# A change to a kernel

A Trainium2 kernel in Tile for eight cores. Each change is traced through the code before it is run; then its result is given, and at the end why.

## The inputs

From the reference program:

~~~python
D_MODEL = 2048
BATCH = 1
SEQ = 256
DEPTH = 1
GRID_W = 64
CTX_LEN = 256
N_MIXERS = 4
ALPHA = (2.0 * DEPTH) ** 0.25
BETA = (8.0 * DEPTH) ** -0.25
Q_BLOCK = 128
ROPE_THETA = 10000.0
LN_EPS = 1e-6
RMS_EPS = 1e-6
N_MOD = 6
HEAD_DIM = 128
GQA_HEADS = D_MODEL // HEAD_DIM
GQA_KV_HEADS = GQA_HEADS // 4
GQA_GROUP = GQA_HEADS // GQA_KV_HEADS
GQA_QKV = (GQA_HEADS + 2 * GQA_KV_HEADS) * HEAD_DIM
DIFF_HEADS = D_MODEL // (2 * HEAD_DIM)
POOL_WINDOWS = (2, 4, 8, 16)
POOL_GROUP = D_MODEL // len(POOL_WINDOWS)
N_GROUPS = 4
EXPERTS_PER_GROUP = 4
N_EXPERTS = N_GROUPS * EXPERTS_PER_GROUP
TOP_K = 2
EXPERT_FF = 3 * D_MODEL // 8
kernel_name = "hybrid_interleaved_diffusion_trunk"
_drawn_inputs = setup_float32
def setup_float32(seed: int = 0) -> dict:
    key = jax.random.key(0)
    ks = iter(jax.random.split(key, 32))
    d, L = D_MODEL, DEPTH
    nA, nB, nC, nD = _n_uses(0), _n_uses(1), _n_uses(2), _n_uses(3)
    def nrm(shape, std):
        return jax.random.normal(next(ks), shape, jnp.float32) * std
    return {
        'x': nrm((BATCH, SEQ, d), 1.0),
        'c': nrm((BATCH, d), 1.0),
        'ctx': nrm((BATCH, CTX_LEN, d), 1.0),
        'c_ctx': nrm((d,), 1.0),
        'mod_w': nrm((L, d, N_MOD * d), 0.5 * d ** -0.5),
        'mod_b': nrm((L, N_MOD * d), 0.02),
        'ln_g': 1.0 + nrm((L, 2, d), 0.05),
        'ln_b': nrm((L, 2, d), 0.02),
        'rt_grp_w': nrm((L, d, N_GROUPS), d ** -0.5),
        'rt_grp_b': nrm((L, N_GROUPS), 0.01),
        'rt_exp_w': nrm((L, d, N_EXPERTS), d ** -0.5),
        'rt_exp_b': nrm((L, N_EXPERTS), 0.01),
        'ex_w_gate': nrm((L, N_EXPERTS, d, EXPERT_FF), d ** -0.5),
        'ex_w_up': nrm((L, N_EXPERTS, d, EXPERT_FF), d ** -0.5),
        'ex_w_down': nrm((L, N_EXPERTS, EXPERT_FF, d), BETA * EXPERT_FF ** -0.5),
        'conv_in_w': nrm((nA, d, 3 * d), d ** -0.5),
        'conv_w': nrm((nA, 3, d), 3 ** -0.5),
        'conv_out_w': nrm((nA, d, d), BETA * d ** -0.5),
        'pool_w': nrm((nB, len(POOL_WINDOWS), POOL_GROUP, POOL_GROUP), BETA * POOL_GROUP ** -0.5),
        'pool_scale': 1.0 + nrm((nB, d), 0.1),
        'gqa_qkv_w': nrm((nC, d, GQA_QKV), d ** -0.5),
        'gqa_qk_norm': 1.0 + nrm((nC, 2, HEAD_DIM), 0.05),
        'gqa_out_w': nrm((nC, GQA_HEADS * HEAD_DIM, d), BETA * d ** -0.5),
        'diff_qkv_w': nrm((nD, d, 3 * d), d ** -0.5),
        'diff_lambda': nrm((nD, 4, HEAD_DIM), 0.1),
        'diff_subln': 1.0 + nrm((nD, 2 * HEAD_DIM), 0.05),
        'diff_out_w': nrm((nD, d, d), BETA * d ** -0.5),
    }
def setup_float32(seed=0):
    import zlib
    import numpy as np
    out = dict(_drawn_inputs(seed))
    spreads = {}
    factors = {'mod_b': 3.306, 'rt_grp_b': 64.0, 'rt_exp_b': 46.954}
    for name, (base, spread) in spreads.items():
        noise = np.random.default_rng([zlib.crc32(name.encode()), seed]).standard_normal(out[name].shape)
        drawn = base * np.exp(spread * noise) if base else spread * noise
        out[name] = __import__('jax').numpy.asarray(drawn.astype(out[name].dtype))
    for name, factor in factors.items():
        out[name] = (out[name] * factor).astype(out[name].dtype)
    return out
def setup_inputs():
    return {k: jnp.asarray(v).astype(jnp.bfloat16) for k, v in setup_float32(0).items()}
~~~

## The kernel

This version passes the check below. Parts that the changes do not touch are left out, as marked.

~~~python
from concourse import bass, mybir
from concourse.libnrt import PhysicalAddress, get_dma_mask_from_physical, logical_to_physical_core_id
ALPHA = 2.0 ** 0.25
EPS = 1e-6
ACT = mybir.ActivationFunctionType
ALU = mybir.AluOpType
AX = mybir.AxisListType
BF = mybir.dt.bfloat16
F32 = mybir.dt.float32
U32 = mybir.dt.uint32
CORES = ("core_a", "core_b", "hbm")
G = [list(range(8))]
KB = 1024
E = mybir.EngineType
ENG = (E.PE, E.DVE, E.Activation, E.Pool, E.SP)
def input_shard_spec():
    return {
        "c": (None, CORES),
        "mod_w": (None, CORES, None),
        "conv_w": (None, None, CORES),
        "conv_out_w": (None, CORES, None),
        "ex_w_gate": (None, CORES, None, None),
        "ex_w_up": (None, CORES, None, None),
        "ex_w_down": (None, CORES, None, None),
    }
def kernel(tc, ins, outs):
# ... lines 27 to 33 left out
    ):
        last = []
        def follow(d, before):
            tc.add_manual_dep(
                d.ins,
                before.ins.name,
                mybir.DependencyInfo(mybir.DependencyClass.Sync, mybir.DependencyReason.DATA),
                reason="pace",
            )
        def load(dst, src, after=(None, None)):
            n = dst.shape[1] // 2
            for h in range(2):
                d = nc.sync.dma_start(out=dst[:, h * n : (h + 1) * n], in_=src[:, h * n : (h + 1) * n])
                if len(last) >= 3:
                    follow(d, last[-3])
                if after[h] is not None:
                    follow(d, after[h])
                last.append(d)
        def at(name, shape, dt, kb):
            return big.tile(shape, dt, name=name, offset=int(kb * KB))
        allp_a = sb.tile([128, 8, 32], F32, name="allp_a")
        allp_b = sb.tile([128, 8, 32], F32, name="allp_b")
        allp_d = sb.tile([128, 8, 16], F32, name="allp_d")
        allp_c = sb.tile([128, 8, 16], F32, name="allp_c")
        recvb = sb.tile([128, 8, 16, 32], BF, name="recvb")
        h2a = sb.tile([128, 8, 512], BF, name="h2a")
        comba = sb.tile([128, 2, 16], F32, name="comba")
        hgy = sb.tile([128, 8, 512], BF, name="hgy")
        send = sb.tile([128, 8, 16, 32], BF, name="send")
# ... lines 63 to 80 left out
        wg, wu, wd = {}, {}, {}
# ... lines 82 to 87 left out
        diag_g = at("diag_g", [128, 16, 128], BF, 72)
        Rr = at("Rr", [128, 2048], BF, 76)
        yg0 = at("yg0", [128, 2048], BF, 80)
        yg1 = [at(f"yg1_{i}", [128, 512], BF, 84 + i) for i in range(2)]
        acts = [at(f"act{f}", [128, 128], BF, 86 + 0.25 * f) for f in range(6)]
        rows1 = sb.tile([128, 128], BF, name="rows1")
        rows2 = sb.tile([128, 128], BF, name="rows2")
# ... lines 95 to 103 left out
        rtb = sb.tile([1, 20], BF, name="rtb")
# ... lines 105 to 109 left out
        pid_sp = nc.sync.partition_id()
        def load_win(i):
            load(
                win[i][:],
                ins["conv_in_w"][0, :, bass.ds(pid_sp * 256 + i * 2048, 256)].rearrange("(a p) f -> p a f", p=128),
            )
        def load_mod(i, after=(None, None)):
            load(mrest[i][:], ins["mod_w"][0, :, i * 2048 : (i + 1) * 2048].rearrange("(a p) f -> p a f", p=128), after)
        def load_g(e, f, after=(None, None)):
            load(wg[e, f][:], ins["ex_w_gate"][0, e, :, f * 256 : (f + 1) * 256].rearrange("(a p) f -> p a f", p=128), after)
        def load_u(e, f, after=(None, None)):
            load(wu[e, f][:], ins["ex_w_up"][0, e, :, f * 256 : (f + 1) * 256].rearrange("(a p) f -> p a f", p=128), after)
        def load_gu(e, f, after=(None, None)):
            load_g(e, f, after)
            load_u(e, f)
        def load_d(e, q):
            load(wd[e, q][:], ins["ex_w_down"][0, e, :, q * 512 : (q + 1) * 512].rearrange("(a p) f -> p a f", p=128))
# ... lines 127 to 132 left out
        ident = sb.tile([128, 128], BF, name="ident")
        upper = sb.tile([128, 128], BF, name="upper")
        ones = sb.tile([128, 128], BF, name="ones")
# ... lines 136 to 142 left out
        dmask = sb.tile([128, 32], F32, name="dmask")
        nc.vector.tensor_reduce(out=dmask[:], in_=ident[:].rearrange("p (q t) -> p t q", q=4), axis=AX.X, op=ALU.add)
        mean_w = sb.tile([128, 128], BF, name="mean_w")
        nc.vector.memset(mean_w[:], 1.0 / 2048)
        iota = sb.tile([128, 128], F32, name="iota")
        nc.gpsimd.iota(iota[:], pattern=[[1, 128]], base=0, channel_multiplier=0, allow_small_or_imprecise_dtypes=True)
        epst = sb.tile([128, 1], F32, name="epst")
        nc.gpsimd.memset(epst[:], EPS / ALPHA**2)
        junk = sb.tile([128, 4], F32, name="junk")
        pid_v = nc.vector.partition_id()
        pt = psp.tile([128, 128], BF, name="pt", tag="p0")
        nc.tensor.transpose(pt[:], rows1[:], ident[:])
        cols1 = sb.tile([128, 128], F32, name="cols1")
        nc.vector.tensor_copy(cols1[:], pt[:])
        s_act = sb.tile([128, 2], BF, name="s_act")
        nc.scalar.activation(s_act[:], cols1[:, 96:98], ACT.Silu)
        pt2 = psp.tile([128, 128], BF, name="pt2", tag="p1")
        nc.tensor.transpose(pt2[:], rows2[:], ident[:])
        cols2 = sb.tile([128, 128], F32, name="cols2")
        nc.vector.tensor_copy(cols2[:], pt2[:])
        g1, g2, b1, b2 = (cols2[:, 16 * i : 16 * i + 16] for i in range(4))
        with tc.collective(
            replica_groups=G,
            shared_outs=[allp_a[:], allp_b[:], allp_c[:], allp_d[:], recvb[:], h2a[:], comba[:], hgy[:]],
            sems=14,
        ) as cc:
            sems = list(cc.sems)
            def warm(after, n, rhs):
                pw = psp.tile([128, 512], F32, name=f"pw{len(warmed)}", tag="p0")
                warmed.append(0)
                for i in range(n):
                    mm = nc.tensor.matmul(pw[:], lhsT=ident[:], rhs=rhs, start=True, stop=True)
                    if i == 0 and after is not None:
                        follow(mm, after)
            warmed = []
            def gemv(ps, col, lhs):
                for a in range(2):
                    nc.tensor.matmul(ps[:, col : col + 1], lhsT=lhs(a), rhs=s_act[:, a : a + 1], start=(a == 0), stop=(a == 1))
            def scatter(src, dst, d0, d1):
                recv = sems.pop()
                inc = cc.remote_dma_broadcast_einops(
                    dst[:, :, d0:d1, :].rearrange("p r d t -> p r (d t)"),
                    src[:, :, d0:d1, :].rearrange("p r d t -> p r (d t)"),
                    remote_sem=recv,
                    rearrange="R p S f -> S p R f",
                )
                return recv, inc
            def send_mod(ps, n, name, allp):
                part = sb.tile([128, n], F32, name=f"part_{name}")
                nc.vector.tensor_copy(part[:], ps)
                recv = sems.pop()
                inc = cc.remote_dma_broadcast_einops(allp[:], part[:], remote_sem=recv, repeat="R p f -> S p R f")
                return recv, inc
            def recv_mod(h, n, name, bias, allp):
                res = sb.tile([128, n], F32, name=f"mod_{name}")
                cc.wait_inc(*h, acquire=[allp[:]])
                nc.vector.tensor_reduce(out=res[:], in_=allp[:].rearrange("p r f -> p f r"), axis=AX.X, op=ALU.add)
                nc.vector.tensor_tensor(out=res[:], in0=res[:], in1=bias, op=ALU.add)
                return res
            pm = psp.tile([128, 32], F32, name="pm", tag="p2")
# ... lines 203 to 205 left out
            rtw = sb.tile([128, 20, 16], BF, name="rtw")
            prt = psp.tile([128, 20, 16], BF, name="prt", tag="p6")
# ... lines 208 to 212 left out
            def transpose_x(t, k):
                px = psp.tile([128, 4, 128], BF, name=f"px{t}{k}", tag=f"p{3 + k}")
                for j in range(4):
                    d = 4 * k + j
                    nc.tensor.transpose(px[:, j, :], x_sb[:, t, d * 128 : (d + 1) * 128], ident[:])
                dst = xTv[:, 4 * k : 4 * k + 4, t * 128 : (t + 1) * 128]
                if k % 2:
                    nc.vector.tensor_copy(dst, px[:])
                else:
                    nc.scalar.copy(dst, px[:])
            for t in range(2):
                for k in range(4):
                    transpose_x(t, k)
                    if (t, k) == (1, 1):
                        mod01 = recv_mod(ha, 32, "a", cols1[:, 0:32], allp_a)
                        sc1 = sb.tile([128, 16], F32, name="sc1")
# ... lines 229 to 241 left out
            for n, i in enumerate((1, 2, 0)):
                for h in range(2):
                    pc = psp.tile([128, 256], F32, name=f"pc{i}{h}", tag=f"p{2 * n + h}")
# ... lines 245 to 248 left out
                    if n == 1 and h == 0:
                        pm2 = psp.tile([128, 16], F32, name="pm2", tag="p7")
# ... lines 251 to 269 left out
            for k in range(8):
                po = psp.tile([128, 2, 256], F32, name=f"po{k}", tag=f"p{k % 7}")
# ... lines 272 to 290 left out
            pm34 = psp.tile([128, 32], F32, name="pm34", tag="p7")
# ... lines 292 to 294 left out
            hb = send_mod(pm34[:], 32, "b", allp_b)
            load_g(0, 0, gate)
            load_u(0, 0)
            nc.scalar.activation(junk[:, 0:1], epst[:], ACT.Sqrt)
            lgx = sb.tile([32, 16], F32, name="lgx")
            nc.gpsimd.memset(lgx[:], -3.0e38)
            wAB = at("wAB", [128, 16, 41], F32, 66)
            ones_f = sb.tile([128, 32], F32, name="ones_f")
            nc.gpsimd.memset(ones_f[:], 1.0)
            nc.gpsimd.memset(wAB[:], 1.0 / 2048)
            def bc_t(v):
                return v.unsqueeze(2).broadcast_to([128, 16, 32])
            def bc_d(v):
                return v.unsqueeze(1).broadcast_to([128, 16, 32])
            pst = psp.tile([128, 64], F32, name="pst", tag="p1")
            pyt = [psp.tile([128, 256], F32, name=f"pyt{h}", tag=f"p{2 + h}") for h in range(2)]
            plg = psp.tile([32, 21], F32, name="plg", tag="p6")
            pz = [psp.tile([128, 256], F32, name=f"pz1{h}", tag=("p0", "p5")[h]) for h in range(2)]
            for h in range(2):
                sl = slice(8 * h, 8 * h + 8)
                cc.wait_inc(*h_o[h], acquire=[recvb[:, :, sl, :]])
                nc.tensor.matmul(pz[h][:], lhsT=ident[:], rhs=xo[:, sl, :].rearrange("p d t -> p (d t)"), start=True, stop=False)
                for r in range(8):
# ... lines 318 to 335 left out
            A2 = sb.tile([128, 16], F32, name="A2")
            B2 = sb.tile([128, 16], F32, name="B2")
# ... lines 338 to 343 left out
            psa = psp.tile([32, 41], F32, name="psa", tag="p7")
# ... lines 345 to 351 left out
            mu = sb.tile([128, 32], F32, name="mu")
            var = sb.tile([128, 32], F32, name="var")
            rs1 = sb.tile([128, 1], F32, name="rs1")
            nmc = sb.tile([128, 2], F32, name="nmc")
            stdm = sb.tile([128, 32], F32, name="stdm")
# ... lines 357 to 368 left out
            h2t = at("h2t", [128, 512], BF, 1)
            nc.vector.tensor_scalar(h2t[:, 0:256], pyt[0][:], nmc[:, 0:1], rs1[:], ALU.add, ALU.mult)
            gate = nc.scalar.activation(h2t[:, 256:512], pyt[1][:], ACT.Identity, bias=nmc[:, 1:2], scale=rs1[:])
            load_g(0, 1, (gate, None))
            nc.scalar.activation(junk[:, 1:2], epst[:], ACT.Silu)
            recv = sems.pop()
            inc = 0
            h2q = h2t[:].rearrange_multi_partition("(k l) f -> k l f", k=8)
            inc = cc.remote_dma_broadcast_einops(h2a[:], h2q, remote_sem=recv, repeat="R k l f -> S (R l) k f")
            h_h2a = recv, inc
            pr = sb.tile([32, 20], F32, name="pr")
            sab = sb.tile([32, 41], F32, name="sab")
            nc.vector.tensor_copy(sab[:], psa[:])
            nmu = sb.tile([32, 1], F32, name="nmu")
# ... lines 383 to 385 left out
            mx = sb.tile([32, 8], F32, name="mx")
            ix = sb.tile([32, 8], U32, name="ix")
            ixf = sb.tile([32, 8], F32, name="ixf")
            oh = sb.tile([32, 4], F32, name="oh")
            nmx = sb.tile([32, 1], F32, name="nmx")
            th = sb.tile([32, 4], F32, name="th")
            lsel = sb.tile([32, 4, 4], F32, name="lsel")
            mx2 = sb.tile([32, 8], F32, name="mx2")
            ix2 = sb.tile([32, 8], U32, name="ix2")
            ixf2 = sb.tile([32, 8], F32, name="ixf2")
            df = sb.tile([32, 1], F32, name="df")
            t2 = sb.tile([32, 1], F32, name="t2")
            den = sb.tile([32, 4], F32, name="den")
            pe = sb.tile([32, 4], F32, name="pe")
            pgs = sb.tile([32, 1], F32, name="pgs")
            w12 = sb.tile([32, 2], F32, name="w12")
# ... lines 402 to 426 left out
            wsel = sb.tile([32, 4], F32, name="wsel")
            wsel2 = sb.tile([32, 4], F32, name="wsel2")
# ... lines 429 to 431 left out
            comb = sb.tile([32, 4, 4], F32, name="comb")
# ... lines 433 to 437 left out
            for t in range(2):
                inc += cc.remote_dma_broadcast_einops(
                    comba[:, t, :], comb[16 * t : 16 * t + 16].rearrange("p a b -> p (a b)"), remote_sem=recv, repeat="R p f -> S (R p) f"
                )
            cc.wait_inc(*h_h2a, acquire=[h2a[:]])
            cc.wait_inc(recv, inc, acquire=[comba[:]])
            x2hi = sb.tile([128, 16, 32], BF, name="x2hi")
            x2lo = sb.tile([128, 16, 32], BF, name="x2lo")
            rsr = sb.tile([128, 32], F32, name="rsr")
# ... lines 447 to 461 left out
            amask = sb.tile([128, 2, 16], BF, name="amask")
            nc.gpsimd.tensor_scalar(amask[:], comba[:], 0.0, None, ALU.is_gt)
            over = sb.tile([1, 2], F32, name="over")
            over_u = sb.tile([1, 1], U32, name="over_u")
# ... lines 466 to 468 left out
            cwt = sb.tile([128, 2, 2], F32, name="cwt")
            nc.vector.tensor_copy(cwt[:], comba[:, :, bass.ds(pid_v * 2, 2)])
            msk = sb.tile([128, 2, 2], BF, name="msk")
            nc.vector.tensor_scalar(msk[:], cwt[:], 0.0, None, ALU.is_gt)
            ppos = psp.tile([128, 2, 2], F32, name="ppos", tag="p5")
# ... lines 474 to 477 left out
            posm = sb.tile([128, 2, 2], F32, name="posm")
            nc.vector.tensor_scalar(posm[:], cwt[:], 0.0, -10000.0, ALU.is_gt, ALU.mult)
            nc.vector.scalar_tensor_tensor(out=posm[:], in0=posm[:], scalar=10000.0, in1=ppos[:], op0=ALU.add, op1=ALU.add)
            S = sb.tile([128, 2, 2, 128], BF, name="S")
            Sw = at("Sw", [128, 2, 2, 128], BF, 66)
            SwT = [sb.tile([128, 256], BF, name=f"SwT{e}") for e in range(2)]
            hg = hgy[:].rearrange("p r f -> p (r f)").rearrange("p (e d c) -> p e d c", e=2, d=16)
            def dispatch():
                for t in range(2):
                    for e in range(2):
                        nc.vector.tensor_scalar(S[:, t, e, :], iota[:], posm[:, t, e : e + 1], None, ALU.is_equal)
                for d2 in range(8):
                    pg = psp.tile([128, 2, 2, 128], F32, name=f"pgat{d2}", tag=f"p{d2 % 4}")
                    for j in range(2):
                        d = 2 * d2 + j
                        for t in range(2):
                            nc.tensor.matmul(
                                pg[:, j], lhsT=h2a[:, d // 4 * 2 + t, d % 4 * 128 : d % 4 * 128 + 128], rhs=S[:, t], start=(t == 0), stop=(t == 1)
                            )
                    for j in range(2):
                        d = 2 * d2 + j
                        if d2 % 2:
                            nc.vector.tensor_scalar(
                                hg[:, :, d, :], pg[:, j], A2[:, d : d + 1], B2[:, d : d + 1], ALU.mult, ALU.add
                            )
                        else:
                            nc.scalar.activation(
                                hg[:, :, d, :], pg[:, j], ACT.Identity, bias=B2[:, d : d + 1], scale=A2[:, d : d + 1]
                            )
            def weigh(transpose):
                for e in range(2):
                    if transpose:
                        ps = psp.tile([128, 256], BF, name=f"psw{e}", tag=f"p{e}")
                        for t in range(2):
                            nc.tensor.transpose(ps[:, t * 128 : (t + 1) * 128], Sw[:, t, e, :], ident[:])
                        nc.vector.tensor_copy(SwT[e][:], ps[:])
                    else:
                        for t in range(2):
                            nc.vector.tensor_scalar(
                                Sw[:, t, e, :], iota[:], posm[:, t, e : e + 1], cwt[:, t, e : e + 1], ALU.is_equal, ALU.mult
                            )
            def mod_c():
                pm5 = psp.tile([128, 16], F32, name="pm5", tag="p2")
                for j in range(16):
                    gemv(pm5, j, lambda a: mrest[5][:, a, j * 128 : (j + 1) * 128])
                hm["c"] = send_mod(pm5[:], 16, "c", allp_c)
            hm = {}
            def gate_up(e, middle=None):
                for f in range(6):
                    if middle and f in (1, 3):
                        middle(f == 3)
                    pgu = psp.tile([128, 2, 128], F32, name=f"pgu{e}{f}", tag=f"p{4 + f % 2}")
                    for i, w in enumerate((wg, wu)):
                        for k in range(16):
                            nc.tensor.matmul(
                                pgu[:, i, :], lhsT=w[e, f // 2][:, k, (f % 2) * 128 : (f % 2 + 1) * 128], rhs=hg[:, e, k, :],
                                start=(k == 0), stop=(k == 15),
                            )
                    sg = sb.tile([128, 128], F32, name="sg", tag="sg", bufs=2)
                    nc.scalar.activation(sg[:], pgu[:, 0, :], ACT.Silu)
                    nc.vector.tensor_tensor(out=acts[f][:], in0=sg[:], in1=pgu[:, 1, :], op=ALU.mult)
            def down(e, q, dst):
                for h in range(2):
                    pd = psp.tile([128, 256], F32, name=f"pd{e}{q}{h}", tag=f"p{6 + h}")
                    for f in range(6):
                        nc.tensor.matmul(
                            pd[:], lhsT=acts[f][:], rhs=wd[e, q][:, f, h * 256 : (h + 1) * 256], start=(f == 0), stop=(f == 5)
                        )
                    if h:
                        nc.scalar.copy(dst[:, 256:512], pd[:])
                    else:
                        nc.vector.tensor_copy(dst[:, 0:256], pd[:])
            dispatch()
            mod_c()
            gate_up(0, weigh)
# ... lines 553 to 556 left out
            pcnt = psp.tile([1, 16], F32, name="pcnt", tag="p3")
# ... lines 558 to 561 left out
            mod5 = recv_mod(hm["c"], 16, "c", cols1[:, 80:96], allp_c)
            nc.vector.tensor_scalar(mod5[:], mod5[:], 1.0 / ALPHA, None, ALU.mult)
            nc.scalar.dma_start(out=Rr[0:1, :], in_=ins["ln_g"][0, 1:2, :])
            nc.scalar.dma_start(out=Rr[64:65, :], in_=ins["ln_b"][0, 1:2, :])
            gate_up(1)
            nc.scalar.activation(junk[:, 2:3], acts[5][:, 0:1], ACT.Sqrt, bias=epst[:], scale=0.0)
            flag = nc.values_load(over_u[:], min_val=0, max_val=1)
            zz = at("zz", [128, 16, 64], BF, 88)
            st = psp.tile([128, 2, 32], F32, name="st", tag="p1")
            yps = [psp.tile([128, 256], F32, name=f"yps{h}", tag=f"p{4 * h}") for h in range(2)]
            def combine(q):
                for h in range(2):
                    pc = psp.tile([128, 2, 256], F32, name=f"pcm{q}{h}", tag=f"p{2 + h}")
                    for j in range(2):
                        jj = 2 * h + j
                        d = 4 * q + jj
                        nc.tensor.matmul(pc[:, j, :], lhsT=yg0[:, d * 128 : (d + 1) * 128], rhs=SwT[0][:], start=True, stop=False)
                        nc.tensor.matmul(
                            pc[:, j, :], lhsT=yg1[q % 2][:, jj * 128 : (jj + 1) * 128], rhs=SwT[1][:], start=False, stop=True
                        )
                    for j in range(2):
                        d = 4 * q + 2 * h + j
                        dst = send[:, :, d, :].rearrange("p r (t q) -> p t r q", t=2)
                        src = pc[:, j, :].rearrange("p (t r q) -> p t r q", t=2, q=16)
                        if h:
                            nc.vector.tensor_scalar(dst, src, mod5[:, d : d + 1], None, ALU.mult)
                        else:
                            nc.scalar.activation(dst, src, ACT.Copy, scale=mod5[:, d : d + 1])
                return scatter(send, recvb, 4 * q, 4 * q + 4)
            def reduce_piece(q):
                cc.wait_inc(*hq[q], acquire=[recvb[:, :, 4 * q : 4 * q + 4, :]])
                pzq = psp.tile([128, 128], F32, name=f"pz{q}", tag=("p5", "p6", "p7", "p5")[q])
                sl = slice(4 * q, 4 * q + 4)
                for n, part in enumerate((x2hi[:, sl, :], x2lo[:, sl, :])):
                    nc.tensor.matmul(pzq[:], lhsT=ident[:], rhs=part.rearrange("p d t -> p (d t)"), start=(n == 0), stop=False)
                for r in range(8):
                    nc.tensor.matmul(
                        pzq[:], lhsT=ident[:], rhs=recvb[:, r, sl, :].rearrange("p d t -> p (d t)"), start=False, stop=(r == 7)
                    )
                zv = pzq[:].rearrange("p (d t) -> p d t", t=32)
                nc.scalar.copy(zz[:, sl, 0:32], zv)
                nc.scalar.activation(zz[:, sl, 32:64], zv, ACT.Square)
            def stat_piece(q):
                for d in range(4 * q, 4 * q + 4):
                    first, lastd = d == 0, d == 15
                    nc.tensor.matmul(
                        st[:], lhsT=mean_w[:], rhs=zz[:, d, :].rearrange("p (a t) -> p a t", a=2), start=first, stop=lastd,
                        skip_group_check=True,
                    )
                for j in range(4):
                    nc.tensor.matmul(
                        yps[j // 2][32 * q : 32 * q + 32, (j % 2) * 128 : (j % 2 + 1) * 128], lhsT=zz[:, 4 * q + j, 0:32],
                        rhs=diag_g[:, 4 * q + j, :], start=(j % 2 == 0), stop=False, tile_position=(0, 32 * q), skip_group_check=True,
                    )
            hq = {}
            def experts_down():
                down(1, 0, yg1[0])
                down(1, 1, yg1[1])
                hq[0] = combine(0)
                down(1, 2, yg1[0])
                hq[1] = combine(1)
                down(1, 3, yg1[1])
                hq[2] = combine(2)
                reduce_piece(0)
                hq[3] = combine(3)
                reduce_piece(1)
                stat_piece(0)
                reduce_piece(2)
                stat_piece(1)
                reduce_piece(3)
                stat_piece(2)
                stat_piece(3)
            def final_norm(yo):
                musq = sb.tile([128, 32], F32, name="musq")
                vr = sb.tile([128, 32], F32, name="vr")
                rstd = sb.tile([128, 1], F32, name="rstd")
                L = sb.tile([128, 32], BF, name="L")
                nc.scalar.activation(musq[:], st[:, 0, :], ACT.Square)
                nc.vector.tensor_tensor(out=vr[:], in0=st[:, 1, :], in1=musq[:], op=ALU.subtract)
                nc.vector.tensor_scalar(vr[:], vr[:], 0.0, None, ALU.max)
                nc.scalar.activation(vr[:], vr[:], ACT.Sqrt, bias=epst[:])
                nc.vector.tensor_scalar(L[0:64, :], st[0:64, 0, :], -1.0, None, ALU.mult)
                nc.vector.tensor_copy(L[64:128, :], vr[64:128, :])
                nc.vector.scalar_tensor_tensor(
                    out=musq[:], in0=vr[:], scalar=1.0, in1=dmask[:], op0=ALU.mult, op1=ALU.mult, accum_out=rstd[:]
                )
                nc.vector.reciprocal(rstd[:], rstd[:])
                for h in range(2):
                    for q in range(4):
                        nc.tensor.matmul(
                            yps[h][32 * q : 32 * q + 32, :], lhsT=L[0:65, :], rhs=Rr[0:65, q * 512 + h * 256 : q * 512 + h * 256 + 256],
                            start=False, stop=True, tile_position=(0, 32 * q), skip_group_check=True,
                        )
                nc.vector.tensor_scalar(yo[:, 0, :], yps[0][:], rstd[:], None, ALU.mult)
                nc.scalar.activation(yo[:, 1, :], yps[1][:], ACT.Copy, scale=rstd[:])
            experts_down()
            yo = at("yo", [128, 2, 256], BF, 90)
            ya = hgy[:].rearrange("p r f -> p (r f)").rearrange("p (h r f) -> p h r f", h=2, r=8)
            ov = out[0, :, :].rearrange("(r t) (q h f) -> h q t r f", t=32, q=4, h=2)
            final_norm(yo)
            recvs = [sems.pop() for h in range(2)]
            for arm in tc.SwitchCoreId([E.Pool], n=128):
# ... lines 664 to 667 left out
                for h in range(2):
# ... lines 669 to 672 left out
                    else:
                        cc.wait_inc(recvs[h], sum(bin(m).count("1") for m in masks[1:]), acquire=[ya[:, h, 1:8]])
            def store():
                for q in range(4):
                    (nc.sync, nc.scalar)[q % 2].dma_start(
                        out=out[0, 0:32, q * 512 : (q + 1) * 512], in_=yo[32 * q : 32 * q + 32].rearrange("p h f -> p (h f)")
                    )
                for h in range(2):
                    for q in range(4):
                        (nc.sync, nc.scalar)[q % 2].dma_start(out=ov[h, q][:, 1:8], in_=ya[32 * q : 32 * q + 32, h, 1:8])
            store()
        with tc.If(flag > 0):
            for q in range(4):
                sl = slice(4 * q, 4 * q + 4)
                pzq = psp.tile([128, 128], F32, name=f"pres{q}", tag=f"p{q}")
                parts = [x2hi[:, sl, :], x2lo[:, sl, :]] + [recvb[:, r, sl, :] for r in range(8)]
                for n, part in enumerate(parts):
                    nc.tensor.matmul(
                        pzq[:], lhsT=ident[:], rhs=part.rearrange("p d t -> p (d t)"), start=(n == 0), stop=(n == 9)
                    )
                hi = x2hi[:, sl, :].rearrange("p d t -> p (d t)")
                nc.vector.tensor_copy(hi, pzq[:])
                nc.vector.tensor_tensor(out=x2lo[:, sl, :].rearrange("p d t -> p (d t)"), in0=pzq[:], in1=hi, op=ALU.subtract)
            wg[0, 0] = at("wg00b", [128, 16, 256], BF, 88)
            load_g(0, 0)
            Sw = at("Swb", [128, 2, 2, 128], BF, 66)
            nc.vector.tensor_scalar(posm[:], posm[:], -128.0, None, ALU.add)
            with tc.collective(replica_groups=G, shared_outs=[recvb[:], hgy[:]], sems=5) as cc:
                sems = list(cc.sems)
                dispatch()
                gate_up(0, weigh)
                wd[1, 3] = at("wd13b", [128, 6, 512], BF, 66)
                load_d(1, 3)
                for q in range(4):
                    down(0, q, yg0[:, q * 512 : (q + 1) * 512])
                gate_up(1)
                zz = at("zzb", [128, 16, 64], BF, 88)
                st = psp.tile([128, 2, 32], F32, name="stb", tag="p1")
                yps = [psp.tile([128, 256], F32, name=f"ypsb{h}", tag=f"p{4 * h}") for h in range(2)]
                experts_down()
# ... lines 713 to 718 left out
                )
                cc.wait_inc(recv, inc, acquire=[hgy[:]])
                for q in range(4):
                    for r in range(8):
# ... lines 723 to 726 left out
~~~

## The check

Each version is built for the chip and then run in the instruction-level simulator with its race detector on. The run must end, and the outputs must be finite and agree with the reference within bounds. A version can fail by a data race, a semaphore race, a deadlock, NaN or inf, wrong values, a read of memory that it has not written, or a refusal by the build. The simulator fills memory that was never written with NaN and refuses most reads of bytes that still belong to an earlier tile. Tile gives a tile its slot at its first write; tiles of one tag take their slots in the order in which the code first writes them, while other ready work may be reordered; a deadlock over slots is found when the kernel is built.

## Change 1, to the kernel above

~~~diff
--- before.py
+++ after.py
@@ -40,15 +40,19 @@
                 mybir.DependencyInfo(mybir.DependencyClass.Sync, mybir.DependencyReason.DATA),
                 reason="pace",
             )
+        def load_half(dst, src, h, after):
+            if h is not None:
+                n = dst.shape[1] // 2
+                dst, src = dst[:, h * n : (h + 1) * n], src[:, h * n : (h + 1) * n]
+            d = nc.sync.dma_start(out=dst, in_=src)
+            if len(last) >= 3:
+                follow(d, last[-3])
+            if after is not None:
+                follow(d, after)
+            last.append(d)
         def load(dst, src, after=(None, None)):
-            n = dst.shape[1] // 2
             for h in range(2):
-                d = nc.sync.dma_start(out=dst[:, h * n : (h + 1) * n], in_=src[:, h * n : (h + 1) * n])
-                if len(last) >= 3:
-                    follow(d, last[-3])
-                if after[h] is not None:
-                    follow(d, after[h])
-                last.append(d)
+                load_half(dst, src, h, after[h])
         def at(name, shape, dt, kb):
             return big.tile(shape, dt, name=name, offset=int(kb * KB))
         allp_a = sb.tile([128, 8, 32], F32, name="allp_a")
@@ -115,15 +119,22 @@
             )
         def load_mod(i, after=(None, None)):
             load(mrest[i][:], ins["mod_w"][0, :, i * 2048 : (i + 1) * 2048].rearrange("(a p) f -> p a f", p=128), after)
+        def src_g(e, f):
+            return ins["ex_w_gate"][0, e, :, f * 256 : (f + 1) * 256].rearrange("(a p) f -> p a f", p=128)
         def load_g(e, f, after=(None, None)):
-            load(wg[e, f][:], ins["ex_w_gate"][0, e, :, f * 256 : (f + 1) * 256].rearrange("(a p) f -> p a f", p=128), after)
+            load(wg[e, f][:], src_g(e, f), after)
         def load_u(e, f, after=(None, None)):
             load(wu[e, f][:], ins["ex_w_up"][0, e, :, f * 256 : (f + 1) * 256].rearrange("(a p) f -> p a f", p=128), after)
         def load_gu(e, f, after=(None, None)):
             load_g(e, f, after)
             load_u(e, f)
         def load_d(e, q):
-            load(wd[e, q][:], ins["ex_w_down"][0, e, :, q * 512 : (q + 1) * 512].rearrange("(a p) f -> p a f", p=128))
+            src = ins["ex_w_down"][0, e, :, q * 512 : (q + 1) * 512].rearrange("(a p) f -> p a f", p=128)
+            if q < 3:
+                load(wd[e, q][:], src)
+            else:
+                for h in range(2):
+                    load_half(wd[e, q][:, :, h * 256 : (h + 1) * 256], src[:, :, h * 256 : (h + 1) * 256], None, None)
         load_win(1)
         load_win(2)
         load_mod(2)
@@ -164,7 +175,7 @@
         with tc.collective(
             replica_groups=G,
             shared_outs=[allp_a[:], allp_b[:], allp_c[:], allp_d[:], recvb[:], h2a[:], comba[:], hgy[:]],
-            sems=14,
+            sems=15,
         ) as cc:
             sems = list(cc.sems)
             def warm(after, n, rhs):
@@ -295,6 +306,7 @@
             hb = send_mod(pm34[:], 32, "b", allp_b)
             load_g(0, 0, gate)
             load_u(0, 0)
+            load_half(wg[0, 1][:], src_g(0, 1), 0, None)
             nc.scalar.activation(junk[:, 0:1], epst[:], ACT.Sqrt)
             lgx = sb.tile([32, 16], F32, name="lgx")
             nc.gpsimd.memset(lgx[:], -3.0e38)
@@ -369,7 +381,7 @@
             h2t = at("h2t", [128, 512], BF, 1)
             nc.vector.tensor_scalar(h2t[:, 0:256], pyt[0][:], nmc[:, 0:1], rs1[:], ALU.add, ALU.mult)
             gate = nc.scalar.activation(h2t[:, 256:512], pyt[1][:], ACT.Identity, bias=nmc[:, 1:2], scale=rs1[:])
-            load_g(0, 1, (gate, None))
+            load_half(wg[0, 1][:], src_g(0, 1), 1, gate)
             nc.scalar.activation(junk[:, 1:2], epst[:], ACT.Silu)
             recv = sems.pop()
             inc = 0
@@ -510,7 +522,9 @@
                         ps = psp.tile([128, 256], BF, name=f"psw{e}", tag=f"p{e}")
                         for t in range(2):
                             nc.tensor.transpose(ps[:, t * 128 : (t + 1) * 128], Sw[:, t, e, :], ident[:])
-                        nc.vector.tensor_copy(SwT[e][:], ps[:])
+                        nc.vector.tensor_copy(
+                            SwT[e][:].rearrange("p (r t q) -> p t r q", r=8, t=2), ps[:].rearrange("p (t r q) -> p t r q", t=2, q=16)
+                        )
                     else:
                         for t in range(2):
                             nc.vector.tensor_scalar(
@@ -522,34 +536,56 @@
                     gemv(pm5, j, lambda a: mrest[5][:, a, j * 128 : (j + 1) * 128])
                 hm["c"] = send_mod(pm5[:], 16, "c", allp_c)
             hm = {}
-            def gate_up(e, middle=None):
-                for f in range(6):
-                    if middle and f in (1, 3):
-                        middle(f == 3)
-                    pgu = psp.tile([128, 2, 128], F32, name=f"pgu{e}{f}", tag=f"p{4 + f % 2}")
+            def gate_up(e, middle):
+                for p in range(3):
+                    pgu = [psp.tile([128, 2, 128], F32, name=f"pgu{e}{p}{j}", tag=f"p{4 + 2 * (p % 2) + j}") for j in range(2)]
+                    sg = [sb.tile([128, 128], F32, name="sg", tag="sg", bufs=2) for j in range(2)]
                     for i, w in enumerate((wg, wu)):
-                        for k in range(16):
-                            nc.tensor.matmul(
-                                pgu[:, i, :], lhsT=w[e, f // 2][:, k, (f % 2) * 128 : (f % 2 + 1) * 128], rhs=hg[:, e, k, :],
-                                start=(k == 0), stop=(k == 15),
-                            )
-                    sg = sb.tile([128, 128], F32, name="sg", tag="sg", bufs=2)
-                    nc.scalar.activation(sg[:], pgu[:, 0, :], ACT.Silu)
-                    nc.vector.tensor_tensor(out=acts[f][:], in0=sg[:], in1=pgu[:, 1, :], op=ALU.mult)
-            def down(e, q, dst):
-                for h in range(2):
+                        middle(p, i)
+                        for k in range(0, 16, 8):
+                            for j in range(2):
+                                for kk in range(k, k + 8):
+                                    nc.tensor.matmul(
+                                        pgu[j][:, i, :], lhsT=w[e, p][:, kk, j * 128 : (j + 1) * 128], rhs=hg[:, e, kk, :],
+                                        start=(kk == 0), stop=(kk == 15),
+                                    )
+                        for j in range(2):
+                            if i == 0:
+                                nc.scalar.activation(sg[j][:], pgu[j][:, 0, :], ACT.Silu)
+                            else:
+                                nc.vector.tensor_tensor(out=acts[2 * p + j][:], in0=sg[j][:], in1=pgu[j][:, 1, :], op=ALU.mult)
+            def down(e, q, dst, halves=(0, 1)):
+                for h in halves:
                     pd = psp.tile([128, 256], F32, name=f"pd{e}{q}{h}", tag=f"p{6 + h}")
                     for f in range(6):
                         nc.tensor.matmul(
                             pd[:], lhsT=acts[f][:], rhs=wd[e, q][:, f, h * 256 : (h + 1) * 256], start=(f == 0), stop=(f == 5)
                         )
-                    if h:
-                        nc.scalar.copy(dst[:, 256:512], pd[:])
+                    if h or e:
+                        nc.scalar.copy(dst[:, h * 256 : (h + 1) * 256], pd[:])
                     else:
                         nc.vector.tensor_copy(dst[:, 0:256], pd[:])
+            def mid0(p, i):
+                if i == 0 and p:
+                    weigh(p == 2)
+            def early(q):
+                for h in range(2):
+                    pc = psp.tile([128, 2, 256], F32, name=f"pe{q}{h}", tag=f"p{2 + h}")
+                    for j in range(2):
+                        d = 4 * q + 2 * h + j
+                        nc.tensor.matmul(pc[:, j, :], lhsT=yg0[:, d * 128 : (d + 1) * 128], rhs=SwT[0][:], start=True, stop=True)
+                    for j in range(2):
+                        d = 4 * q + 2 * h + j
+                        if h:
+                            nc.vector.tensor_scalar(c0[:, d, :], pc[:, j, :], mod5[:, d : d + 1], None, ALU.mult)
+                        else:
+                            nc.scalar.activation(c0[:, d, :], pc[:, j, :], ACT.Copy, scale=mod5[:, d : d + 1])
+            def mid1(p, i):
+                if (p, i) in ((1, 0), (1, 1), (2, 0)):
+                    early(p + i - 1 if p == 1 else 2)
             dispatch()
             mod_c()
-            gate_up(0, weigh)
+            gate_up(0, mid0)
             for q in range(4):
                 load_d(1, q)
             for q in range(4):
@@ -563,37 +599,62 @@
             nc.vector.tensor_scalar(mod5[:], mod5[:], 1.0 / ALPHA, None, ALU.mult)
             nc.scalar.dma_start(out=Rr[0:1, :], in_=ins["ln_g"][0, 1:2, :])
             nc.scalar.dma_start(out=Rr[64:65, :], in_=ins["ln_b"][0, 1:2, :])
-            gate_up(1)
+            c0 = at("c0", [128, 12, 256], F32, 92)
+            gate_up(1, mid1)
             nc.scalar.activation(junk[:, 2:3], acts[5][:, 0:1], ACT.Sqrt, bias=epst[:], scale=0.0)
             flag = nc.values_load(over_u[:], min_val=0, max_val=1)
             zz = at("zz", [128, 16, 64], BF, 88)
             st = psp.tile([128, 2, 32], F32, name="st", tag="p1")
-            yps = [psp.tile([128, 256], F32, name=f"yps{h}", tag=f"p{4 * h}") for h in range(2)]
+            parts = ((0, 4), (4, 8), (8, 12), (12, 14), (14, 16))
+            def token_rows(v):
+                return v.rearrange("p (r t) -> p r t", r=8)
+            def send_row(d):
+                return send[:, :, d, :]
             def combine(q):
                 for h in range(2):
                     pc = psp.tile([128, 2, 256], F32, name=f"pcm{q}{h}", tag=f"p{2 + h}")
                     for j in range(2):
                         jj = 2 * h + j
-                        d = 4 * q + jj
-                        nc.tensor.matmul(pc[:, j, :], lhsT=yg0[:, d * 128 : (d + 1) * 128], rhs=SwT[0][:], start=True, stop=False)
                         nc.tensor.matmul(
-                            pc[:, j, :], lhsT=yg1[q % 2][:, jj * 128 : (jj + 1) * 128], rhs=SwT[1][:], start=False, stop=True
+                            pc[:, j, :], lhsT=yg1[q % 2][:, jj * 128 : (jj + 1) * 128], rhs=SwT[1][:], start=True, stop=True
                         )
                     for j in range(2):
                         d = 4 * q + 2 * h + j
-                        dst = send[:, :, d, :].rearrange("p r (t q) -> p t r q", t=2)
-                        src = pc[:, j, :].rearrange("p (t r q) -> p t r q", t=2, q=16)
-                        if h:
-                            nc.vector.tensor_scalar(dst, src, mod5[:, d : d + 1], None, ALU.mult)
-                        else:
-                            nc.scalar.activation(dst, src, ACT.Copy, scale=mod5[:, d : d + 1])
-                return scatter(send, recvb, 4 * q, 4 * q + 4)
+                        nc.vector.scalar_tensor_tensor(
+                            out=send_row(d), in0=token_rows(pc[:, j, :]), scalar=mod5[:, d : d + 1], in1=token_rows(c0[:, d, :]),
+                            op0=ALU.mult, op1=ALU.add,
+                        )
+                hq[q] = scatter(send, recvb, *parts[q])
+            def combine_last():
+                pc = [psp.tile([128, 2, 256], F32, name=f"pcl{j}", tag=f"p{4 * j}") for j in range(2)]
+                for a in range(2):
+                    for j in range(2):
+                        d = 12 + 2 * a + j
+                        nc.tensor.matmul(
+                            pc[j][:, a, :], lhsT=yg0[:, d * 128 : (d + 1) * 128], rhs=SwT[0][:], start=(a == 0), stop=False,
+                            skip_group_check=True,
+                        )
+                return pc
+            def combine_last_part(pc, a):
+                for j in range(2):
+                    d = 12 + 2 * a + j
+                    nc.tensor.matmul(
+                        pc[j][:, a, :], lhsT=yg1[1][:, (2 * a + j) * 128 : (2 * a + j + 1) * 128], rhs=SwT[1][:], start=False, stop=True,
+                        skip_group_check=True,
+                    )
+                    src = token_rows(pc[j][:, a, :])
+                    if j:
+                        nc.vector.tensor_scalar(send_row(d), src, mod5[:, d : d + 1], None, ALU.mult)
+                    else:
+                        nc.scalar.activation(send_row(d), src, ACT.Copy, scale=mod5[:, d : d + 1])
+                hq[3 + a] = scatter(send, recvb, *parts[3 + a])
             def reduce_piece(q):
-                cc.wait_inc(*hq[q], acquire=[recvb[:, :, 4 * q : 4 * q + 4, :]])
-                pzq = psp.tile([128, 128], F32, name=f"pz{q}", tag=("p5", "p6", "p7", "p5")[q])
-                sl = slice(4 * q, 4 * q + 4)
-                for n, part in enumerate((x2hi[:, sl, :], x2lo[:, sl, :])):
-                    nc.tensor.matmul(pzq[:], lhsT=ident[:], rhs=part.rearrange("p d t -> p (d t)"), start=(n == 0), stop=False)
+                sl = slice(*parts[q])
+                n = 32 * (sl.stop - sl.start)
+                cc.wait_inc(*hq[q], acquire=[recvb[:, :, sl, :]])
+                pzq = psp.tile([128, n], F32, name=f"pz{q}", tag=("p5", "p6", "p7", "p5", "p6")[q])
+                for i, part in enumerate((x2hi[:, sl, :], x2lo[:, sl, :])):
+                    nc.tensor.matmul(pzq[:], lhsT=ident[:], rhs=part.rearrange("p d t -> p (d t)"), start=(i == 0), stop=False)
                 for r in range(8):
                     nc.tensor.matmul(
                         pzq[:], lhsT=ident[:], rhs=recvb[:, r, sl, :].rearrange("p d t -> p (d t)"), start=False, stop=(r == 7)
@@ -601,51 +662,57 @@
                 zv = pzq[:].rearrange("p (d t) -> p d t", t=32)
                 nc.scalar.copy(zz[:, sl, 0:32], zv)
                 nc.scalar.activation(zz[:, sl, 32:64], zv, ACT.Square)
-            def stat_piece(q):
-                for d in range(4 * q, 4 * q + 4):
-                    first, lastd = d == 0, d == 15
+            def stat_piece(i):
+                for d in range(*parts[i]):
                     nc.tensor.matmul(
-                        st[:], lhsT=mean_w[:], rhs=zz[:, d, :].rearrange("p (a t) -> p a t", a=2), start=first, stop=lastd,
+                        st[:], lhsT=mean_w[:], rhs=zz[:, d, :].rearrange("p (a t) -> p a t", a=2), start=(d == 0), stop=(d == 15),
                         skip_group_check=True,
                     )
-                for j in range(4):
+                for d in range(*parts[i]):
+                    q, j = d // 4, d % 4
                     nc.tensor.matmul(
-                        yps[j // 2][32 * q : 32 * q + 32, (j % 2) * 128 : (j % 2 + 1) * 128], lhsT=zz[:, 4 * q + j, 0:32],
-                        rhs=diag_g[:, 4 * q + j, :], start=(j % 2 == 0), stop=False, tile_position=(0, 32 * q), skip_group_check=True,
+                        yps[j // 2][32 * q : 32 * q + 32, (j % 2) * 128 : (j % 2 + 1) * 128], lhsT=zz[:, d, 0:32],
+                        rhs=diag_g[:, d, :], start=(j % 2 == 0), stop=False, tile_position=(0, 32 * q), skip_group_check=True,
                     )
             hq = {}
             def experts_down():
+                pcl = combine_last()
                 down(1, 0, yg1[0])
                 down(1, 1, yg1[1])
-                hq[0] = combine(0)
+                combine(0)
                 down(1, 2, yg1[0])
-                hq[1] = combine(1)
-                down(1, 3, yg1[1])
-                hq[2] = combine(2)
+                combine(1)
+                down(1, 3, yg1[1], (0,))
+                combine(2)
+                combine_last_part(pcl, 0)
+                down(1, 3, yg1[1], (1,))
+                combine_last_part(pcl, 1)
+            def statistics():
                 reduce_piece(0)
-                hq[3] = combine(3)
                 reduce_piece(1)
                 stat_piece(0)
                 reduce_piece(2)
                 stat_piece(1)
                 reduce_piece(3)
                 stat_piece(2)
+                reduce_piece(4)
                 stat_piece(3)
+                stat_piece(4)
             def final_norm(yo):
                 musq = sb.tile([128, 32], F32, name="musq")
                 vr = sb.tile([128, 32], F32, name="vr")
                 rstd = sb.tile([128, 1], F32, name="rstd")
                 L = sb.tile([128, 32], BF, name="L")
-                nc.scalar.activation(musq[:], st[:, 0, :], ACT.Square)
+                nc.vector.tensor_scalar(L[0:64, :], st[0:64, 0, :], -1.0, None, ALU.mult)
+                nc.vector.tensor_copy(musq[:], st[:, 0, :])
+                nc.vector.tensor_tensor(out=musq[:], in0=musq[:], in1=musq[:], op=ALU.mult)
                 nc.vector.tensor_tensor(out=vr[:], in0=st[:, 1, :], in1=musq[:], op=ALU.subtract)
-                nc.vector.tensor_scalar(vr[:], vr[:], 0.0, None, ALU.max)
-                nc.scalar.activation(vr[:], vr[:], ACT.Sqrt, bias=epst[:])
-                nc.vector.tensor_scalar(L[0:64, :], st[0:64, 0, :], -1.0, None, ALU.mult)
-                nc.vector.tensor_copy(L[64:128, :], vr[64:128, :])
+                nc.vector.tensor_scalar(vr[:], vr[:], 0.0, EPS / ALPHA**2, ALU.max, ALU.add)
+                nc.scalar.activation(L[64:128, :], vr[64:128, :], ACT.Sqrt)
                 nc.vector.scalar_tensor_tensor(
                     out=musq[:], in0=vr[:], scalar=1.0, in1=dmask[:], op0=ALU.mult, op1=ALU.mult, accum_out=rstd[:]
                 )
-                nc.vector.reciprocal(rstd[:], rstd[:])
+                nc.gpsimd.tensor_scalar(rstd[:], rstd[:], -0.5, None, ALU.pow)
                 for h in range(2):
                     for q in range(4):
                         nc.tensor.matmul(
@@ -655,6 +722,8 @@
                 nc.vector.tensor_scalar(yo[:, 0, :], yps[0][:], rstd[:], None, ALU.mult)
                 nc.scalar.activation(yo[:, 1, :], yps[1][:], ACT.Copy, scale=rstd[:])
             experts_down()
+            yps = [psp.tile([128, 256], F32, name=f"yps{h}", tag=f"p{4 * h}") for h in range(2)]
+            statistics()
             yo = at("yo", [128, 2, 256], BF, 90)
             ya = hgy[:].rearrange("p r f -> p (r f)").rearrange("p (h r f) -> p h r f", h=2, r=8)
             ov = out[0, :, :].rearrange("(r t) (q h f) -> h q t r f", t=32, q=4, h=2)
@@ -685,8 +754,8 @@
             for q in range(4):
                 sl = slice(4 * q, 4 * q + 4)
                 pzq = psp.tile([128, 128], F32, name=f"pres{q}", tag=f"p{q}")
-                parts = [x2hi[:, sl, :], x2lo[:, sl, :]] + [recvb[:, r, sl, :] for r in range(8)]
-                for n, part in enumerate(parts):
+                addends = [x2hi[:, sl, :], x2lo[:, sl, :]] + [recvb[:, r, sl, :] for r in range(8)]
+                for n, part in enumerate(addends):
                     nc.tensor.matmul(
                         pzq[:], lhsT=ident[:], rhs=part.rearrange("p d t -> p (d t)"), start=(n == 0), stop=(n == 9)
                     )
@@ -695,21 +764,25 @@
                 nc.vector.tensor_tensor(out=x2lo[:, sl, :].rearrange("p d t -> p (d t)"), in0=pzq[:], in1=hi, op=ALU.subtract)
             wg[0, 0] = at("wg00b", [128, 16, 256], BF, 88)
             load_g(0, 0)
+            wu[0, 0] = at("wu00b", [128, 16, 256], BF, 96)
+            load_u(0, 0)
             Sw = at("Swb", [128, 2, 2, 128], BF, 66)
             nc.vector.tensor_scalar(posm[:], posm[:], -128.0, None, ALU.add)
-            with tc.collective(replica_groups=G, shared_outs=[recvb[:], hgy[:]], sems=5) as cc:
+            with tc.collective(replica_groups=G, shared_outs=[recvb[:], hgy[:]], sems=6) as cc:
                 sems = list(cc.sems)
                 dispatch()
-                gate_up(0, weigh)
+                gate_up(0, mid0)
                 wd[1, 3] = at("wd13b", [128, 6, 512], BF, 66)
                 load_d(1, 3)
                 for q in range(4):
                     down(0, q, yg0[:, q * 512 : (q + 1) * 512])
-                gate_up(1)
+                c0 = at("c0b", [128, 12, 256], F32, 92)
+                gate_up(1, mid1)
                 zz = at("zzb", [128, 16, 64], BF, 88)
                 st = psp.tile([128, 2, 32], F32, name="stb", tag="p1")
+                experts_down()
                 yps = [psp.tile([128, 256], F32, name=f"ypsb{h}", tag=f"p{4 * h}") for h in range(2)]
-                experts_down()
+                statistics()
                 yo = at("yob", [128, 2, 256], BF, 90)
                 final_norm(yo)
                 recv = sems.pop()
~~~

### Trace

1. The diff, hunk by hunk.
 - `load_half` is split out of `load`. It queues one DMA on `nc.sync`, paced by `last[-3]`.
 - `load_d` for `q == 3` is split by columns (256 + 256) instead of by the middle axis.
 - `sems` goes 14 to 15, and 5 to 6 in the fallback.
 - Half 0 of `wg[0, 1]` is queued after `load_u(0, 0)`, and half 1 stays behind `gate`.
 - `SwT` columns are stored in (r t q) order.
 - `gate_up` runs in pairs over tags p4 to p7 with a `middle(p, i)` callback.
 - `down` gets `halves`; `early` fills the new `c0` at 92 KiB through tags p2 and p3.
 - `combine`, `combine_last` and `combine_last_part` use p2/p3 and p0/p4, with five scatters.
 - `reduce_piece` and `stat_piece` run over `parts`; `yps` is created after `experts_down`.
 - `final_norm` changes its arithmetic. The fallback renames `parts`, reloads `wu[0, 0]` at 96 KiB and makes `c0b`.

2. Loads. With `h=None`, `load_half` takes `wd[e, q][:, :, h * 256 : (h + 1) * 256]`, shape [128, 6, 256], from a source of the same shape. The two calls cover columns 0 to 511. For `wg[0, 1]`, halves 0 and 1 cover middle-axis rows 0:8 and 8:16, so the whole tile is written. At the second call `gate` is the activation just above it. Does half 0 now land on bytes still in use? The offset of `wg[0, 1]` is in left-out lines, so this cannot be settled from print. The printed tiles written between the two places, such as `wAB` at 66 KiB and `h2t` at 1 KiB, show no overlap with a known offset.

3. Semaphores. The `hq` scatters in the first collective number `hq[0]` to `hq[4]`, one more than before, so 15 matches. In the fallback five scatters plus `recv = sems.pop()` make 6. Each scatter has its own semaphore, and `reduce_piece(q)` waits on `hq[q]` with `parts[q]`, the same slice that was sent.

4. Token order. `ps` column t·128 + r·16 + q goes to `SwT` column r·32 + t·16 + q. A matmul with that rhs gives columns r·32 + t', and `token_rows` views them as [p, 8, 32], matching `send[:, :, d, :]`. The old code placed (t, r, q) at row r, position t·16 + q, which is the same element. All users of `SwT` printed (`early`, `combine`, both `combine_last` functions) use the new order. `c0` is stored in that order too.

5. `gate_up`. p=0 takes p4, p5; p=1 takes p6, p7; p=2 takes p4, p5 again, after the multiply of p=0 released them. Within a pair, `pgu[0]` gets kk 0..7, then `pgu[1]` 0..7, then `pgu[0]` 8..15: separate banks, so neither start clears the other's partial sum. For i=1, kk=0 has `start=True` in the bank that holds the finished i=0 result. By the Trainium skill's PSUM page a first matmul clears written-bits over the bank, not data, so `pgu[j][:, 0, :]` survives. The `Silu` is issued before the i=1 matmuls, and Tile orders a same-bank read before the later write. `sg` has 2 slots, and each pass uses 2, freed by that pass's multiplies. Weight index `w[e, p]` with j·128 equals the old f//2 and f%2; output `acts[2 * p + j]` covers 0..5.

6. Callbacks. `mid0` gives `weigh(False)` at p=1 and `weigh(True)` at p=2, so `Sw` is written before its transposes, and `SwT` before any combine. `mid1` gives `early(0)` at (1,0), `early(1)` at (1,1), `early(2)` at (2,0). Their d values run 0..11, exactly the 12 rows of `c0`. `yg0` and `mod5` were made before `gate_up(1)`; the fallback prints its `down(0, q, ...)` before `c0b`.

7. `c0` space: 12·256·4 = 12288 bytes, 92 to 104 KiB. `zz` is 2 KiB at 88 and `yo` is 1 KiB at 90, ending at 91, so there is no overlap. In the fallback `wg00b` ends at 96 and `wu00b` runs 96 to 104; both are read by `gate_up(0)` before `c0b` is first written. The new reload of `wu[0, 0]` supplies weights that the first `c0` would have displaced. First-phase weight offsets are left out.

8. `combine` for q=0..2. d reaches 11, and `scalar_tensor_tensor` computes pc·mod5 + c0, with one PSUM input and one fp32 SBUF input. That equals the old scaled sum. Both column groups of a `pcm` bank now use `start=True, stop=True`; nothing accumulates later, so the cleared bits do no harm.

9. `combine_last`. Each `pc[j]` is 2·256·4 = 2048 bytes, one bank. Order in bank p0: a=0 with start, then a=1 without. The first clears the bits, so does a=1 add onto old contents? Its columns are clear, so it overwrites. The later `yg1` matmuls have `start=False` and add on set bits. No start occurs in p0 or p4 in between: `down` uses p6/p7 and `combine` p2/p3. For d = 12 + 2a + j, `yg1[1]` column (2a+j)·128 is right: a=0 needs columns 0..255, written by `down(1, 3, yg1[1], (0,))`, and a=1 needs 256..511, written by halves (1,). `down(1, 3)` overwrites `yg1[1]` after `combine(1)` read it, an order Tile keeps.

10. Slot deadlock question: `yps` also uses p0 and p4. Its first write is in `stat_piece(0)`, reached only from `statistics()`, after both `combine_last_part` calls. The `pcl` readers come earlier in code, so the slots come free. Before that, p4's last owner is the p=2 `pgu`, read before `combine_last`. `pz` tags p5, p6, p7, p5, p6 follow the last `pd` on p6/p7. No cycle appears.

11. Statistics. Pieces run d 0..15 in order, so `st` starts at 0 and stops at 15. Piece 3 (d 12, 13) gives q=3, j=0,1 in `yps[0]`; piece 4 gives j=2,3 in `yps[1]`. Each bank × quadrant gets its start on the even j, then the odd j overwrites clear columns. Every `zz` row is written by its `reduce_piece` first. `reduce_piece(3)` has n=64, matching 2·32.

12. `final_norm`. `vr` is max(var, 0) + EPS/ALPHA², the constant in `epst`. `L[64:128]` gets its root and `L[0:64]` gets −mean, so the `L[0:65]` rows are all written. `dmask` picks p mod 32, so `rstd` sums to that token's variance, and the power −0.5 gives 1/std. The old path took the root before the sum; with a single nonzero term the results agree. The new GpSimd op reads and writes SBUF only, which satisfies the rule against GpSimd touching PSUM. Whether that engine takes `pow`, the Trainium skill does not say; nothing printed forbids it.

13. Names. `yps`, `c0` and `st` are looked up when the inner functions run, and the fallback rebinds each before use. Renaming to `addends` keeps `parts` intact for the second `experts_down`.

14. Weighing. No printed line gives a fault. The riskiest new access is the half-filled `pcl` bank, closed by `start=(a == 0)` and the absence of another start in p0 or p4. What remains open is the unseen offset of `wg[0, 1]` for the early load, and the GpSimd power. The forecast is that the version passes.

Verdict before the run: it passes the check (chance of passing: 77 in 100).

### Result

The version was refused by the build.

~~~text
AssertionError: tensor_scalar on nc.gpsimd: op0=pow and op1=bypass must each be one of bypass, add, subtract, mult, max, min, is_equal, is_gt, is_ge, is_le, is_lt, the Pool engine's TENSOR_SCALAR op set (neuron-cc: NCC_IXCG966 "Instruction engine check failed (Pool)"; a bit-vector op pair is a Vector-engine-only form there, NCC_IBIR766). not_equal and the bit-vector ops run on nc.vector.tensor_scalar; divide, pow, mod and abs_max on neither engine's tensor_scalar
~~~

## Trying a fix

The message refuses a `tensor_scalar` on `nc.gpsimd` with `op0=pow` and `op1=bypass`: `pow` is outside the listed Pool set, and the message also excludes it from `nc.vector.tensor_scalar`. The change's line `nc.gpsimd.tensor_scalar(rstd[:], rstd[:], -0.5, None, ALU.pow)` is that call, left open by step 12. It stands there because `vr` now stays a variance plus `EPS / ALPHA**2`, so the masked sum puts a variance in `rstd`. A reciprocal alone, as before the change, would give 1/variance. A repair has to supply both the root and the inverse on engines that have them: a ScalarE `Sqrt` of `rstd`, then the VectorE reciprocal. Moving `pow` to VectorE would be refused too. The other printed Pool `tensor_scalar`, for `amask`, uses `is_gt`, which is allowed. `final_norm` serves both phases, so one place suffices.

~~~diff
--- before.py
+++ after.py
@@ -713,5 +713,6 @@
                     out=musq[:], in0=vr[:], scalar=1.0, in1=dmask[:], op0=ALU.mult, op1=ALU.mult, accum_out=rstd[:]
                 )
-                nc.gpsimd.tensor_scalar(rstd[:], rstd[:], -0.5, None, ALU.pow)
+                nc.scalar.activation(rstd[:], rstd[:], ACT.Sqrt)
+                nc.vector.reciprocal(rstd[:], rstd[:])
                 for h in range(2):
                     for q in range(4):
~~~

Both operations already occur in `final_norm` in supported forms, and their in-place chain on `rstd` is a tracked dependency. The sum has one nonzero term, a variance plus a positive constant, so root and reciprocal are finite and give 1/std. No tile, slot or semaphore is added. The remaining risk is a second fault hidden by the build stop: the unseen offset of `wg[0, 1]`, the space of `c0`, or the shared `pcl` banks. None shows in the printed lines. Chance of passing: 85 in 100.

The patched version passed the check.

The run confirms that the build takes the `Sqrt` and `reciprocal` pair and that the outputs agree; the patched version was not run on a chip. The patch cures the fault and gives up only the Pool placement of this step. The forecast's "Both operations already occur in `final_norm`" is false of the failing version: the change had removed `nc.vector.reciprocal(rstd[:], rstd[:])`, and only `Sqrt` remained. The pass does not show the left-out offset of `wg[0, 1]`.

## Why change 1 failed

The rule comes from the build's message: an engine's `tensor_scalar` takes a fixed set of operations, and the power is in neither Pool's set nor VectorE's. The assertion depends on engine and operation alone; no schedule, buffer or value enters into it. Before the change the root was taken by a ScalarE activation ahead of the masked sum, and `nc.vector.reciprocal` finished the value, so no power was needed.

On a chip. The build refuses this version, so no program exists and nothing reaches a chip.

The trace in hindsight. Step 12 reached the right line and closed it wrongly. It checked that the new GpSimd operation touches SBUF only, then let the operation pass because "nothing printed forbids it". That treats the absence of a printed ban as permission. Step 14 listed the power as open and still forecast a pass, naming the `pcl` bank as the riskiest access instead. Its sentence "No printed line gives a fault" is false: the `pow` line is printed in the diff.

The printed code held a warning. The other `nc.gpsimd.tensor_scalar` in view uses `ALU.is_gt`, and `ALU.pow` appeared nowhere in the printed passing kernel, which used `ACT.Sqrt` and `nc.vector.reciprocal` for this value. The exact list could not be read from the code; a first use of an operation on an engine deserved to be the leading risk.

Step 9 holds: between `combine_last` and the two `combine_last_part` calls no start falls in p0 or p4, and the patched version, which keeps those lines, passed.

To carry over. When a change moves arithmetic to another engine, check the operation itself as well as the operands' memory: `tensor_scalar` takes `pow` on neither Pool nor VectorE, and an operation that an engine uses nowhere else in the kernel is an unproved claim.
